# A change to a kernel

A Trainium2 kernel in Tile. Each change is traced through the code before it is run; then its result is given, and at the end why.

## The inputs

From the reference program:

~~~python
D_MODEL = 1024
BATCH = 1
SEQ = 512
DEPTH = 2
N_A_LAYERS = DEPTH // 2
N_B_LAYERS = DEPTH - N_A_LAYERS
CONV_WIDTH = 31
HEAD_DIM = 64
N_HEADS = D_MODEL // HEAD_DIM
N_KV_HEADS = N_HEADS // 4
GROUP = N_HEADS // N_KV_HEADS
WINDOW = 128
BLOCK = 128
N_BUCKETS = 32
MAX_DISTANCE = 128
D_FF = -(-8 * D_MODEL // (3 * 256)) * 256
EPS = 1e-6
NEG_INF = -1e30
kernel_name = "yoco_conformer_swa_sink_hybrid"
_drawn_inputs = setup_inputs
def setup_inputs(seed: int = 0) -> dict:
    key = jax.random.key(seed)
    ks = jax.random.split(key, 24)
    f32 = jnp.float32
    D, HD, KVD = D_MODEL, N_HEADS * HEAD_DIM, N_KV_HEADS * HEAD_DIM
    nrm = lambda k, shape, scale: jax.random.normal(k, shape, f32) * scale
    gain = lambda k, shape: 1.0 + 0.05 * jax.random.normal(k, shape, f32)
    return {
        "x": jax.random.normal(ks[0], (BATCH, SEQ, D), f32),
        "norm_mix": gain(ks[1], (DEPTH, D)),
        "norm_ffn": gain(ks[2], (DEPTH, D)),
        "conv_w_pw1": nrm(ks[3], (N_A_LAYERS, D, 2 * D), D ** -0.5),
        "conv_b_pw1": nrm(ks[4], (N_A_LAYERS, 2 * D), 0.02),
        "conv_w_dw": nrm(ks[5], (N_A_LAYERS, CONV_WIDTH, D), CONV_WIDTH ** -0.5),
        "conv_b_dw": nrm(ks[6], (N_A_LAYERS, D), 0.02),
        "conv_ln_g": gain(ks[7], (N_A_LAYERS, D)),
        "conv_ln_b": nrm(ks[8], (N_A_LAYERS, D), 0.02),
        "conv_w_pw2": nrm(ks[9], (N_A_LAYERS, D, D), D ** -0.5),
        "conv_b_pw2": nrm(ks[10], (N_A_LAYERS, D), 0.02),
        "norm_kv": gain(ks[11], (D,)),
        "w_kv": nrm(ks[12], (D, 2 * KVD), D ** -0.5),
        "w_q": nrm(ks[13], (N_B_LAYERS, D, HD), D ** -0.5),
        "w_o": nrm(ks[14], (N_B_LAYERS, HD, D), HD ** -0.5),
        "sinks": nrm(ks[15], (N_B_LAYERS, N_HEADS), 0.5),
        "rel_bias": nrm(ks[16], (N_BUCKETS, N_HEADS), 0.5),
        "ffn_w_up": nrm(ks[17], (DEPTH, D, 2 * D_FF), D ** -0.5),
        "ffn_w_down": nrm(ks[18], (DEPTH, D_FF, D), D_FF ** -0.5),
        "norm_final": gain(ks[19], (D,)),
    }
def setup_inputs(seed=0):
    import zlib
    import numpy as np
    out = dict(_drawn_inputs(seed))
    spreads = {}
    factors = {'conv_b_pw1': 3.659, 'conv_ln_b': 4.162, 'norm_kv': 4.739, 'sinks': 8.0}
    for name, (base, spread) in spreads.items():
        noise = np.random.default_rng([zlib.crc32(name.encode()), seed]).standard_normal(out[name].shape)
        drawn = base * np.exp(spread * noise) if base else spread * noise
        out[name] = __import__('jax').numpy.asarray(drawn.astype(out[name].dtype))
    for name, factor in factors.items():
        out[name] = (out[name] * factor).astype(out[name].dtype)
    return out
~~~

## The kernel

This version passes the check below. Parts that the changes do not touch are left out, as marked.

~~~python
from contextlib import ExitStack, nullcontext
import numpy as np
import concourse.bass as bass
import concourse.tile as tile
from concourse import mybir
from concourse.masks import make_identity
from concourse._compat import with_exitstack
F32 = mybir.dt.float32
F32R = mybir.dt.float32r
AF = mybir.ActivationFunctionType
ALU = mybir.AluOpType
PSUM = bass.MemoryType.PSUM
DRAM = bass.MemoryType.DRAM
P = 128
D = 1024
S = 512
FF = 2816
KT = D // P
FT = FF // P
TAPS = 31
PAD = TAPS - 1
NH = 16
HD = 64
NBLK = S // P
BAND = 2 * P
NBUCKET = 32
EPS = 1e-6
# ... lines 28 to 37 stand in the diff
ROUND_COLS = [4 * sum(ROUNDS[:ct]) for ct in range(KT + 1)]
Q_HEADS = [g * 8 + s * 4 + j for g in range(2) for j in range(4) for s in range(2)]
HEAD_COLS = np.concatenate([np.arange(h * HD, (h + 1) * HD) for h in Q_HEADS])
PARAM_COLS = {}
_c = 0
for _n, _k in (("mix0", 8), ("mix1", 8), ("ffn0", 8), ("ffn1", 8), ("b1", 16), ("bdw", 8),
               ("lng", 8), ("lnb", 8), ("b2", 8), ("kv", 8), ("fin", 8)):
    PARAM_COLS[_n] = _c
    _c += _k
NPARAM = _c
def chunk_plan():
    plan = []
    def pw1():
        plan.extend(("pw1", ct, half) for ct in range(KT) for half in range(2))
    def pw2():
        for g in range(2):
            for kp in range(KT // 2):
                plan.append(("pw2", kp, g))
    def ups(layer, lo, hi):
        for pair in range(lo, hi):
            if pair >= PLAIN[layer]:
                plan.extend(("prod", layer, pair, j) for j in range(7))
                continue
            for half in range(2):
                for which in range(2):
# ... lines 63 to 70 stand in the diff
                plan.append(("down", layer, kp, g))
    pw1()
    pw2()
    for part in HALVES0:
        ffn(0, *part)
    for part in range(2):
        for half in range(2):
            plan.append(("kv", part, half))
    for quarter in range(4):
        for half in range(2):
            plan.append(("q", half, quarter))
    for part in range(2):
        for g in range(2):
            for kp in range(2):
                plan.append(("o", part * 2 + kp, g))
    for part in HALVES1:
        ffn(1, *part)
    ups(1, *LAST)
    for kp in range(*LAST):
        for g in range(2):
            plan.append(("down", 1, kp, g))
    return plan
PLAN = chunk_plan()
CHUNKS = [c for c in dict.fromkeys(PLAN) if "prod" not in c[0]]
CHUNKS += [("up", layer, pair, half, which) for layer in range(2) for pair in range(PLAIN[layer], FT // 2)
           for which in range(2) for half in range(2)]
CHUNKS += [("dn", layer, key, half, which) for _, layer, key, j in (c for c in PLAN if c[0] == "dprod") if j == 0
           for which in range(2) for half in range(2)]
CHUNK_AT = {c: i for i, c in enumerate(CHUNKS)}
def lay_weights(w):
    out = np.zeros((len(CHUNKS), P, 1024), np.float32)
    q = w["w_q"][0][:, HEAD_COLS]
    o = w["w_o"][0][HEAD_COLS, :]
    for i, c in enumerate(CHUNKS):
# ... lines 105 to 117 stand in the diff
        else:
            src = {"pw2": w["conv_w_pw2"][0], "o": o}.get(c[0])
            if src is None:
                src = w["ffn_w_down"][c[1]]
            kp, g = c[-2], c[-1]
            t = src[kp * 256:(kp + 1) * 256, g * 512:(g + 1) * 512].reshape(2, P, 512)
        out[i, :, 0:t.shape[0] * t.shape[2]] = t.transpose(1, 0, 2).reshape(P, -1)
    return out
def lay_rounds(w):
    taps = w["conv_w_dw"][0].reshape(TAPS, KT, 4, 32)
    t = np.empty((4, 32, ROUND_COLS[-1]), np.float32)
    for ct, r in enumerate(ROUNDS):
        j = TAPS - N_DIAG[ct] - 4 * r
        part = taps[j:j + 4 * r, ct].reshape(r, 4, 4, 32)
        t[:, :, ROUND_COLS[ct]:ROUND_COLS[ct + 1]] = part.transpose(1, 3, 2, 0).reshape(4, 32, 4 * r)
    return t.reshape(P, -1)
def lay_params(w):
    vecs = {
# ... lines 136 to 139 left out
        "b2": w["conv_b_pw2"][0], "kv": w["norm_kv"], "fin": w["norm_final"],
    }
    return np.concatenate([vecs[n].reshape(-1, P) for n in PARAM_COLS]).T.copy()
def band_onehot():
    dist = np.arange(128)
    half = NBUCKET // 2
# ... lines 146 to 155 left out
def hybrid_trunk(ctx: ExitStack, tc: tile.TileContext, xT, W, prm_in, wdw_in, rnd_in, sinks, relb, onehot, fin, out):
    nc = tc.nc
    cpool = ctx.enter_context(tc.tile_pool(name="const", bufs=1))
    quads = ctx.enter_context(tc.tile_pool(name="quads", bufs=11))
    wpool = ctx.enter_context(tc.tile_pool(name="wts", bufs=4))
    tmp = ctx.enter_context(tc.tile_pool(name="tmp", bufs=5))
    small = ctx.enter_context(tc.tile_pool(name="small", bufs=4))
    ps = ctx.enter_context(tc.tile_pool(name="ps", bufs=8, space=PSUM))
    dpool = ctx.enter_context(tc.tile_pool(name="dram", bufs=1, space=DRAM))
    ctr = [0]
    def uid(s):
        ctr[0] += 1
        return f"{s}{ctr[0]}"
    def bank():
        return ps.tile([P, 512], F32, tag="bank", name=uid("bank"))
    def quad(dt=F32R):
        return quads.tile([P, 4, 512], dt, tag="quad", name=uid("quad"))
    def temp():
        return tmp.tile([P, 512], F32, tag="tmp", name=uid("tmp"))
    def f32(ap):
        return ap.bitcast(F32)
# ... lines 177 to 183 stand in the diff
    def width(i):
        return N_DOWN * 256 if PLAN[i][0] == "dprod" else 1024
    def load_block(i):
        kind, layer, key, j = PLAN[i]
        if j == 0:
            four[kind, layer, key] = str_pool[0].tile([P, 3, 1024], F32, tag="blocks", name=uid("blocks"))
        if j < 2:
            w = width(i)
# ... lines 192 to 198 stand in the diff
            if j:
                nc.sync.dma_start(f[:, 2, 0:w], part(1, 1))
    def block(i):
# ... lines 202 to 208 stand in the diff
            return a12
        if j == 2:
# ... lines 211 to 218 stand in the diff
        while stream["dma"] < min(len(PLAN), upto):
            i = stream["dma"]
            kind, j = PLAN[i][0], PLAN[i][-1]
            if "prod" in kind:
                if str_pool[0] is None or j == 0 and block_until[-2] >= stream["split"]:
                    return
# ... lines 225 to 231 stand in the diff
                stream["dma"] += 1
                continue
            if raw_until[-4] >= stream["split"]:
                return
            raw_until.append(i)
            r = wpool.tile([P, 1024], F32, tag="raw", name=uid("raw"), bufs=4)
            nc.sync.dma_start(r, W[CHUNK_AT[PLAN[i]]])
            raws[i] = r
            stream["dma"] += 1
# ... lines 241 to 247 stand in the diff
            split_chunk(i)
    def split_chunk(i):
        r = block(i) if "prod" in PLAN[i][0] else raws.pop(i)
        w = width(i)
        stream["split"] = i + 1
        hi = wpool.tile([P, 1024], F32R, tag="whi", name=uid("whi"))[:, 0:w]
        lo = wpool.tile([P, 1024], F32R, tag="wlo", name=uid("wlo"))[:, 0:w]
        with ExitStack() as hold:
            for ins in held[0]:
                hold.enter_context(tc.issue_after(ins))
            done = (nc.scalar.copy(hi, r).ins, lo_engine[0].tensor_sub(lo, r, f32(hi)).ins)
        splits[i] = (hi, lo)
        return done
    class Turn:
        last = None
        def __call__(self, op, *args, **kw):
            with tc.issue_after(self.last) if self.last is not None else nullcontext():
                self.last = op(*args, **kw).ins
    jobs, background, rate, seen = [], [], [0], [0]
    def job(gen, *points):
        jobs.append([gen, points, 0])
    def due_at(points, g):
        for (g0, n0), (g1, n1) in zip(points, points[1:]):
# ... lines 271 to 273 left out
    def pace():
        g = seen[0] = seen[0] + 1
        for j in list(jobs):
            while j[2] < due_at(j[1], g):
# ... lines 278 to 281 left out
    def tick(n):
        while n > 0 and background:
            if next(background[0], "end") == "end":
                background.pop(0)
            else:
                n -= 1
    def flush():
        for j in jobs:
            for _ in j[0]:
                pass
        jobs.clear()
        tick(1 << 30)
    due = [0.0]
    def get(*key):
        advance()
        pace()
        due[0] += rate[0]
        tick(int(due[0]))
        due[0] -= int(due[0])
        i = stream["use"]
        assert PLAN[i] == key, (PLAN[i], key)
        stream["use"] += 1
        hi, lo = splits.pop(i)
        n = {"pw1": 4, "kv": 4, "up": 4, "q": 4, "prod": 4, "dprod": N_DOWN}.get(key[0], 2)
        sh = dict(a=n)
        return tuple(w.rearrange("p (a b) -> p a b", **sh) for w in (hi, lo))
# ... lines 308 to 315 left out
    def mm3(out, w, x, start, stop, **kw):
        nc.tensor.matmul(out, w[0], x[0], start=start, stop=False, **kw)
        nc.tensor.matmul(out, w[0], x[1], start=False, stop=False, **kw)
        nc.tensor.matmul(out, w[1], x[0], start=False, stop=stop, **kw)
# ... lines 320 to 325 left out
    HALF = (slice(0, 256), slice(256, 512))
# ... lines 327 to 337 left out
    for i in range(2):
        early.append(tuple(wpool.tile([P, 1024], dt, tag=tag, name=uid(tag), **kw) for dt, tag, kw in
# ... lines 340 to 358 left out
    idle = bank()
    for _ in range(N_WARM):
# ... lines 361 to 369 left out
    def col(name, i):
        c = PARAM_COLS[name] + i
        return prm[:, c:c + 1]
    class Rms:
# ... lines 374 to 378 left out
        def add(self, t, eng=nc.gpsimd, own=False):
            sq = temp()
            if own:
                eng.tensor_mul(sq, t, t)
            else:
                nc.scalar.square(sq, t)
            if eng in self.acc:
                eng.tensor_add(sq, self.acc[eng], sq)
            self.acc[eng] = sq
        def step1(self):
# ... lines 389 to 392 left out
            parts = [(i, a) for a in self.acc.values() for i in range(NBLK)]
            for n, (i, a) in enumerate(parts):
                self.matmul(st[:, i:i + 1], a[:, i * P:(i + 1) * P], ones_c, start=n == 0, stop=n == len(parts) - 1)
            ms = small.tile([P, 4], F32, tag="ms", name=uid("ms"))
            self.had = nc.vector.tensor_scalar(ms, st[:, 0:4], 1.0 / D, EPS, op0=ALU.mult, op1=ALU.add).ins
            self.rs = small.tile([P, 4], F32, tag="rs", name=uid("rs"))
            nc.gpsimd.tensor_tensor(self.rs, ms, mhalf, op=ALU.pow)
# ... lines 400 to 411 left out
    def new_bc():
        return tmp.tile([P, 512], F32, tag="rsbc", name=uid("rsbc"), bufs=1)
    def split_scaled(dst, src, g):
        nc.scalar.mul(dst[0], src, g)
        nc.vector.scalar_tensor_tensor(dst[1], src, g, f32(dst[0]), op0=ALU.mult, op1=ALU.subtract)
    def split(dst, src):
        nc.scalar.copy(dst[0], src)
        nc.vector.tensor_sub(dst[1], src, f32(dst[0]))
    def cut(pair, tok):
        return pair[0][:, tok], pair[1][:, tok]
    def down_group(keys, act_of):
        banks = [bank() for _ in range(4)]
        last = len(keys) - 1
        for ci, (key, kts) in enumerate(keys):
            whi, wlo = get(*key)
            order = [(k, m) for k in range(2) for m in range(4)]
            if ci == last:
                order = [(k, m) for m in range(4) for k in range(2)]
            for k, m in order:
# ... lines 431 to 442 stand in the diff
                t = h[g * 4 + m]
                nc.vector.tensor_add(t, banks[m], t)
                if on_h is not None:
                    on_h(g * 4 + m)
    def halves(t):
        return t.rearrange("p (m s) -> p m s", m=2)
    class Rights:
        SLOT = (0, 1, 2, 4, 5, 3, 6)
        def __init__(self):
            self.hi, self.lo = [], []
        def add(self):
            for t in (self.hi, self.lo):
                if len(t) < N_DOWN - 1:
                    q = quads.tile([P, 8, 256], F32R, tag="quad", name=uid("quad"))
                else:
                    q = hid_pool[0].tile([P, 8, 256], F32R, tag="hid", name=uid("hid"))
                t.append(q)
        def put(self, slot, src):
            n = src.shape[1]
            split(tuple(t[-1][:, slot:slot + n, :] for t in (self.hi, self.lo)), src)
        def finish(self, b1, b2):
            self.add()
# ... lines 465 to 468 left out
            nc.vector.scalar_tensor_tensor(b2[:, 0], t[:, 0], -1.0, b2[:, 1], op0=ALU.mult, op1=ALU.subtract)
            self.put(2, b2)
            self.put(4, t)
            nc.vector.scalar_tensor_tensor(b1[:, 1], b2[:, 0], -1.0, b1[:, 1], op0=ALU.mult, op1=ALU.subtract)
            self.put(6, b1[:, 1:2])
        def factor(self, j, k):
            return tuple(t[k][:, self.SLOT[j], :] for t in (self.hi, self.lo))
    def down_prod(layer, lo, hid, on_h):
        last = N_DOWN - 1
        for ms in range(2):
            a, b, c = (bank() for _ in range(3))
            def rows(half, tok):
                return hT[:, 4 * half + 2 * ms:4 * half + 2 * ms + 2, tok]
            def add(half, tok, src, op=ALU.add):
                t = rows(half, tok)
                nc.vector.tensor_tensor(t, t, src.rearrange("p (m s) -> p m s", m=2), op=op)
            def product(j, w, dst, ks, first, stop):
                order = [(k, m) for m in range(2) for k in ks] if len(ks) > 1 else [(k, m) for k in ks for m in range(2)]
                for n, (k, m) in enumerate(order):
                    sl = slice(m * P, (m + 1) * P)
                    mm3(dst[:, m * 256:(m + 1) * 256], (w[0][:, k, sl], w[1][:, k, sl]), hid.factor(j, k),
# ... lines 490 to 506 stand in the diff
            add(0, HALF[1], c)
            if on_h is not None:
                for m in range(2):
                    on_h(2 * ms + m)
            whole(6, a, False, True)
            add(1, HALF[0], a, ALU.subtract)
            if on_h is not None:
                for m in range(2):
                    on_h(4 + 2 * ms + m)
    def ffn_up(layer, lo, hi, xg, rms):
        hid = Act(2 * (hi - lo))
        def evac(pair, banks):
            rs_bc = rms.step2()
            for m in range(2):
                t1, t2 = temp(), temp()
                nc.vector.tensor_mul(t1, banks[m], rs_bc)
                nc.scalar.activation(t1, t1, AF.Silu)
                nc.vector.tensor_mul(t2, banks[2 + m], rs_bc)
                nc.gpsimd.tensor_mul(t2, t1, t2)
                split(hid[2 * (pair - lo) + m], t2)
        for pair in range(lo, hi):
            banks = [bank() for _ in range(4)]
            for half in range(2):
                for which in range(2):
                    whi, wlo = get("up", layer, pair, half, which)
                    order = [(k, m) for k in range(4) for m in range(2)]
                    if half == 1:
                        order = [(k, m) for m in range(2) for k in range(4)]
                    for k, m in order:
                        sl = slice(m * P, (m + 1) * P)
                        mm3(banks[which * 2 + m], (whi[:, k, sl], wlo[:, k, sl]), xg[half * 4 + k],
                            half == 0 and k == 0, half == 1 and k == 3)
                    if half == 0 and which == 1:
                        rms.step1()
            evac(pair, banks)
        return hid
    def right_factors(row, x):
        tiles = [str_pool[0].tile([P, 3, 1024], F32, tag="blocks", name=uid("blocks")) for _ in range(2)]
        b = [[t[:, n] for n in range(2)] for t in tiles]
        t3 = tiles[0][:, 2]
        def parts(j, src, sign=1):
            hi, lo = quad_of(j)
            if sign > 0:
                nc.scalar.copy(hi, src)
                nc.vector.tensor_sub(lo, src, f32(hi))
            else:
                nc.scalar.mul(hi, src, -1.0)
                nc.vector.scalar_tensor_tensor(lo, src, -1.0, f32(hi), op0=ALU.mult, op1=ALU.subtract)
        def quad_of(j):
            q = quads.tile([P, 2, 4, 256], F32R, tag="quad", name=uid("quad"))
            x[j] = q
            return tuple(q[:, n].rearrange("p k s -> p (k s)") for n in range(2))
        def rows(half):
            for k in range(4):
                i = half * 4 + k
                dst = tiles[half][:, 0:2].rearrange("p j (k s) -> p j k s", k=4)[:, :, k, :]
                row(i, dst)
                if k % 2:
                    yield
        (b11, b12), (b21, b22) = b
        yield from rows(0)
        parts(0, b11)
        yield
        yield from rows(1)
        parts(1, b21)
        yield
        nc.vector.tensor_sub(t3, b22, b12)
        nc.vector.tensor_sub(b12, b11, b12)
        yield
        nc.vector.tensor_add(b11, b22, b12)
        parts(2, b11, -1)
        yield
        parts(3, b12)
        yield
        parts(4, t3)
        yield
        parts(5, b22)
        yield
        nc.vector.tensor_sub(b21, b11, b21)
        parts(6, b21)
        yield
    def ffn_prod(layer, lo, hi, xs, rights=None):
        hid = Act(2 * (hi - lo)) if rights is None else rights
        for pair in range(lo, hi):
            a, b, c = (bank() for _ in range(3))
            g1, g2 = temp(), temp()
            def hidden(u, g, tok):
                nc.vector.scalar_tensor_tensor(g, u, -1.0, g, op0=ALU.mult, op1=ALU.mult)
                if rights is not None:
                    return
                i = 2 * (pair - lo)
                split(tuple(q[:, i % 4:i % 4 + 2, tok] for q in hid.q[i // 4]), halves(g))
            def product(j, dst, first, last):
                whi, wlo = get("prod", layer, pair, j)
                x = xs[j]
                for n, (k, m) in enumerate((k, m) for m in range(2) for k in range(4)):
                    sl = slice(m * P, (m + 1) * P)
                    mm3(dst[:, m * 256:(m + 1) * 256], (whi[:, k, sl], wlo[:, k, sl]), (x[:, 0, k, :], x[:, 1, k, :]),
                        first and n == 0, last and n == 7, skip_group_check=True)
            def copied(src):
                t = temp()
                nc.scalar.copy(t, src)
                return t
            product(0, a, True, False)
            nc.scalar.copy(g1, a)
            product(1, b, True, True)
            nc.vector.tensor_add(g1, b, g1)
            nc.scalar.activation(g1, g1, AF.Silu)
            product(2, a, False, False)
            nc.scalar.copy(g2, a)
            product(3, c, True, False)
            t3 = copied(c)
            product(4, a, False, False)
            nc.vector.tensor_add(t3, a, t3)
            product(5, c, False, True)
            nc.vector.tensor_add(g2, c, g2)
            nc.scalar.activation(g2, g2, AF.Silu)
            hidden(t3, g2, HALF[1])
            product(6, a, False, True)
            hidden(a, g1, HALF[0])
            if rights is not None:
                rights.finish(halves(g1), halves(g2))
        return hid
    class Next:
# ... lines 631 to 633 left out
        def on_h(self, i):
# ... lines 635 to 648 left out
    with conv_stage:
# ... lines 650 to 670 left out
        x = Act(KT)
        y = four_by()
        slots = four_by()
# ... lines 674 to 680 left out
        tables = [quads.tile([P, 64, 32], F32, tag="quad", name=uid("tables")) for _ in range(2)]
        sel3 = cv.tile([P, 3], F32, tag="sel", name="sel", bufs=1)
# ... lines 683 to 685 left out
        nc.vector.scalar_tensor_tensor(sel, ident[:, 64:128:32], 1.0 / D, sel, op0=ALU.mult, op1=ALU.add)
        def next_of(kind, tiles):
            used[kind] += 1
            return tiles[used[kind] % len(tiles)]
        acts, dves = Turn(), Turn()
        weights_of = {}
        for ct, r in enumerate(ROUNDS):
            at = ROUND_COLS[ct] - ROUND_COLS[ct // 4 * 4]
            weights_of[ct] = tables[ct // 4][:, at:at + 4 * r, :]
        def round_weights(cts, after=None):
            for ct in cts:
                at, n = ROUND_COLS[ct], 4 * ROUNDS[ct]
                with tc.issue_after(after) if after is not None else nullcontext():
                    after = nc.vector.tensor_mul(weights_of[ct], eye.unsqueeze(1).to_broadcast([P, n, 32]),
                                                 rnd[:, at:at + n].unsqueeze(2).to_broadcast([P, n, 32])).ins
            return after
        for k in range(KT):
            g = col("mix0", k)
            acts(nc.scalar.mul, x[k][0], h[k], g)
            dves(nc.vector.scalar_tensor_tensor, x[k][1], h[k], g, f32(x[k][0]), op0=ALU.mult, op1=ALU.subtract)
            for i, a, b in {0: ((0, 0, 256),), 1: ((0, 256, 512),), 2: ((0, 512, 1024),),
                            4: ((1, 0, 256),), 5: ((1, 256, 512),), 6: ((1, 512, 1024),)}.get(k, ()):
# ... lines 708 to 713 stand in the diff
        rms0 = Rms(new_bc(), in_turn)
        total = None
        for k in range(KT):
            sq = temp()
            acts(nc.scalar.square, sq, h[k])
            if total is not None:
                dves(nc.vector.tensor_add, sq, total, sq)
            total = sq
            if k == 2:
                held[0] = (acts.last, dves.last)
                acts.last, dves.last = split_chunk(2)
        rms0.acc[nc.vector] = total
        held[0] = (acts.last, dves.last)
        split_limit[0] = 5
        copies = Turn()
        class Conv:
# ... lines 730 to 735 left out
            def project(self, inside):
                ct = self.ct
                self.lin, self.gt = bank(), bank()
                for half in range(2):
                    whi, wlo = get("pw1", ct, half)
                    order = [(k, w) for k in range(4) for w in (1, 0)]
                    if half:
                        order = [(k, w) for w in (1, 0) for k in range(4)] if ct else order
                    for n, (k, w) in enumerate(order):
                        sl = slice(w * P, (w + 1) * P)
                        mm3_in_turn((self.lin, self.gt)[w], (whi[:, k, sl], wlo[:, k, sl]), x[half * 4 + k],
                                    half + k == 0, half == 1 and k == 3)
                        inside(half, n)
            def gate(self):
                ct = self.ct
                rs_bc = rms0.step2()
                a = self.a = cv.tile([P, PAD + S], F32, tag="apad", name=uid("apad"), bufs=3)
# ... lines 753 to 755 left out
                gated = nc.scalar.activation(sig, sig, AF.Sigmoid, bias=col("b1", KT + ct)).ins
# ... lines 757 to 761 left out
                row = PAD + S
# ... lines 763 to 782 left out
            def rounds(self, half=None):
                if not self.n_diag:
                    self.c = bank()
                tok, c = (slice(0, S), self.c) if half is None else (HALF[half], self.c[half])
# ... lines 787 to 794 left out
            def products(self):
                ct, acc = self.ct, None
                for j in range(self.nd, self.j0):
                    pr = next_of(0, slots)
                    src = self.a[:, j:j + S]
# ... lines 800 to 808 left out
            def taps(self):
                ct, nd, c = self.ct, self.nd, bank()
                for i in range(nd):
                    src, to = self.a[:, i:i + S], y[ct] if i == nd - 1 else c
# ... lines 813 to 818 left out
            def last(self):
# ... lines 820 to 834 left out
        def sums(*cts):
            if st[0] is None:
                st[0] = bank()
            src = []
            for i in cts:
                sq = next_of(1, sqs)
                nc.scalar.square(sq, y[i])
                src += [y[i], sq]
            for n, t in enumerate(src):
                in_turn(st[0][n * 32:(n + 1) * 32, :], ones32, t, start=cts[0] == 0, stop=cts[0] == KT - 2 - n // 2 * 2)
        def idle(n):
            t = bank()
            for _ in range(n):
                in_turn(t, ones_m, y[0], start=True, stop=True)
# ... lines 849 to 855 left out
        def last_sums(b, c, half):
            tok = HALF[half]
            halves_turn(nc.vector.tensor_copy, y[KT - 1][:, tok], c[half])
            sq = next_of(1, sqs)
            silu_after.append(nc.scalar.square(sq[:, tok], c[half]).ins)
            for i, t in enumerate((y[KT - 1], sq)):
                for n in range(2 * half, 2 * half + 2):
                    in_turn(b[:, 2 * n + i:2 * n + i + 1], t[:, n * P:(n + 1) * P], inv_d, start=False,
                            stop=i == 1 and n == NBLK - 1)
        halves_turn, silu_after = Turn(), []
        def scales(b):
            with tc.issue_after(silu_after[-1]):
                nc.scalar.activation(warm, warm, AF.Silu)
            dve = Turn()
            mv, m2, var, rr = (small.tile([P, 4], F32, tag=n, name=uid(n)) for n in ("mv", "m2", "var", "rr"))
            dve(nc.vector.tensor_copy, mv, b[:, 0:8:2])
            dve(nc.vector.tensor_mul, m2, mv, mv)
# ... lines 873 to 879 stand in the diff
        def inside(ct):
            def at(half, n):
                if ct == 1 and (half, n) == (0, 5):
                    rms0.step1()
                    round_weights((0, 1, 2, 3), rms0.had)
                if ct == 1 and (half, n) == (1, 1):
                    rms0.step2()
                    convs[0].gate()
                    split_limit[0] = 2 * KT
                    held[0] = (convs[0].gated,)
# ... lines 890 to 892 left out
                if half == 1 and n == 7 and ct == 2:
                    convs[0].rounds()
                    convs[0].last()
                if half == 0 and n == 7 and 3 <= ct < KT - 2:
                    convs[ct - 2].rounds()
                    convs[ct - 2].last()
# ... lines 899 to 902 left out
                        table_rows()
                    if ct == 4:
                        shift_rows()
                    if ct in (5, 6):
                        sums(2 * ct - 10, 2 * ct - 9)
            return at
        table_in()
        for ct, c in enumerate(convs):
# ... lines 911 to 918 stand in the diff
        split_limit[0] = 1 << 30
        held[0] = (tapped.last, convs[KT - 2].joined)
        advance()
        end = convs[KT - 1]
        end.diagonals()
        sums(KT - 4, KT - 3)
        sums(KT - 2)
        b = None
        for half in range(2):
            end.rounds(half)
            end.join(half)
            b = means() if b is None else b
            last_sums(b, end.c, half)
        pm, prs = scales(b)
        z = Act(KT)
        dve, act, ts = Turn(), Turn(), [temp() for _ in range(KT)]
        for i in range(KT):
            t, ln = ts[i], dict(scale=col("lng", i), bias=col("lnb", i))
# ... lines 937 to 946 left out
        dve(nc.vector.tensor_sub, z[KT - 1][1], ts[KT - 1], f32(z[KT - 1][0]))
    def pw2(z, nxt):
        for g in range(2):
            banks = down_group([(("pw2", kp, g), 2 * kp) for kp in range(KT // 2)], lambda kt: z[kt])
            for m in range(4):
                i = g * 4 + m
                nc.vector.scalar_tensor_tensor(h[i], banks[m], col("b2", i), h[i], op0=ALU.add, op1=ALU.add)
                nxt.on_h(i)
    attn = ExitStack()
    def open_blocks():
        blocks = ExitStack()
        str_pool[0] = blocks.enter_context(tc.tile_pool(name="blocks", bufs=2))
        hid_pool[0] = blocks.enter_context(tc.tile_pool(name="hid", bufs=2))
        dma_ahead[0] = 9
        return blocks
    def close_blocks(blocks):
        blocks.close()
        str_pool[0] = hid_pool[0] = None
        dma_ahead[0] = 6
    blocks = open_blocks()
    def read_bias():
        for p in range(0, P, 16):
            yield
            nc.sync.dma_start(bias[p:p + 16, :, :],
                              bass.AP(tensor=fd.tensor, offset=fd.offset + 127 - p,
                                      ap=[[NH * 3 * P - 1, 16], [3 * P, NH], [1, BAND]]))
    def factors(gain, n, x):
        for _ in range(4):
            yield
        rs2 = n.rms.step2().rearrange("p (j s) -> p j s", j=2)
        def row(i, dst):
            nc.vector.scalar_tensor_tensor(dst, h[i].rearrange("p (j s) -> p j s", j=2), col(gain, i), rs2,
                                           op0=ALU.mult, op1=ALU.mult)
        yield from right_factors(row, x)
    def ffn_parts(layer, parts, n, on_h=None):
        gain = n.gains[0]
# ... lines 983 to 989 stand in the diff
            ffn_part(layer, part, right, None, on_h if part == parts - 1 else None)
        return right
    n0 = Next(("ffn0",))
    pw2(z, n0)
    nxt = Next(("kv", "mix1"))
    if True:
        ffn_parts(0, 4, n0, nxt.on_h)
        close_blocks(blocks)
        bias = attn.enter_context(tc.tile_pool(name="table", bufs=1)).tile([P, NH, BAND], F32, tag="bias", name="bias")
        job(read_bias(), (seen[0], 0), (seen[0] + 4, 9))
        at = attn.enter_context(tc.tile_pool(name="attn", bufs=2))
        x, rms = nxt.x, nxt.rms
        background.append(nxt.later())
        rate[0] = 2
        xkv = x["kv"]
        kq = quads.tile([P, 2, 2, 512], F32R, tag="quad", name="kq")
        vq = quads.tile([P, 4, 2, 2, HD], F32, tag="quad", name=uid("vq"))
        kb = [bank() for _ in range(2)]
        for half in range(2):
            whi, wlo = get("kv", 0, half)
# ... lines 1010 to 1023 stand in the diff
                        half == 0 and k == 0, half == 1 and k == 3)
            if half == 0:
                rs_bc = rms.step2()
                rs = rms.rs
                for m in range(2):
                    t = temp()
                    nc.vector.tensor_mul(t, kb[m], rs_bc)
                    split((kq[:, 0, m, :], kq[:, 1, m, :]), t)
        flush()
        rate[0] = 0
# ... lines 1034 to 1038 left out
        def query(gp, jp, on_step=None):
            qs[gp, jp] = None
            banks = [bank() for _ in range(2)]
            for half in range(2):
                whi, wlo = get("q", half, 2 * gp + jp)
                order = [(k, m) for k in range(4) for m in range(2)]
                if half == 1:
                    order = [(k, m) for m in range(2) for k in range(4)]
                for n, (k, m) in enumerate(order):
                    sl = slice(m * P, (m + 1) * P)
                    mm3_in_turn(banks[m], (whi[:, k, sl], wlo[:, k, sl]), xq[half * 4 + k], half == 0 and k == 0, half == 1 and k == 3)
                    if half == 1 and k == 3:
# ... lines 1051 to 1054 left out
                        split((qs[gp, jp][:, m, :], qs[gp, jp][:, 2 + m, :]), t)
                    if n == 2 and on_step is not None:
                        on_step()
        class Unit:
# ... lines 1059 to 1105 left out
            def values(self):
# ... lines 1107 to 1115 left out
                hi, lo = (os_[gp, jp][:, 2 * a:2 * a + 2, self.qt] for a in range(2))
                src = po.rearrange("p (j q) -> p j q", j=2)
# ... lines 1118 to 1140 left out
        for part in range(2):
            for g in range(2):
                chunks = [get("o", part * 2 + kp, g) for kp in range(2)]
                for ms in ((0, 1), (2, 3)):
                    banks = {m: bank() for m in ms}
                    order = [(kt, m) for kt in range(4) for m in ms]
                    for n, (kt, m) in enumerate(order):
                        sl = slice(m * P, (m + 1) * P)
# ... lines 1149 to 1159 left out
    blocks = open_blocks()
    right = ffn_parts(1, len(HALVES1), nxt)
    hid = ffn_prod(1, *LAST, right)
    close_blocks(blocks)
    res = ctx.enter_context(tc.tile_pool(name="res", bufs=2))
    gain = res.tile([P, D], F32, tag="gain", name="gain", bufs=1)
    nc.sync.dma_start(gain, fin.to_broadcast([P, D]))
    chunks = {}
    class Block:
# ... lines 1169 to 1177 left out
        def down(self, kp, g):
            if (kp, g) not in chunks:
                chunks[kp, g] = get("down", 1, kp, g)
            whi, wlo = chunks[kp, g]
# ... lines 1182 to 1208 left out
    pairs = range(*LAST)
# ... lines 1210 to 1225 left out
def kernel(**inputs):
# ... lines 1227 to 1242 left out
    args = [nc.dram_tensor(n, a.shape, mybir.dt.from_np(a.dtype), kind="ExternalInput").ap()
            for n, a in arrays.items()]
    args.append(nc.dram_tensor("out_0_dram", (S, D), F32, kind="ExternalOutput").ap())
# ... lines 1246 to 1249 left out
~~~

## The check

Each version is built for the chip and then run in the instruction-level simulator with its race detector on. The run must end, and the outputs must be finite and agree with the reference within bounds. A version can fail by a data race, a semaphore race, a deadlock, NaN or inf, wrong values, a read of memory that it has not written, or a refusal by the build. The simulator fills memory that was never written with NaN and refuses most reads of bytes that still belong to an earlier tile. Tile gives a tile its slot at its first write; tiles of one tag take their slots in the order in which the code first writes them, while other ready work may be reordered; a deadlock over slots is found when the kernel is built.

## Change 1, to the kernel above

~~~diff
--- before.py
+++ after.py
@@ -28,10 +28,12 @@
 NEG = -1e30
 N_WARM = 9
 HALVES0 = ((0, 2), (2, 5), (5, 8), (8, 11))
-HALVES1 = ((0, 2), (2, 5), (5, 8), (8, 9))
+HALVES1 = ((0, 3), (3, 6), (6, 9))
 PLAIN = (2, 2)
 LAST = (9, 11)
 N_DOWN = 3
+D_ORDER = (0, 1, 3, 2, 4, 5, 6)
+KV_ORDER = (0, 1, 4, 5, 2, 3, 6, 7)
 ROUNDS = (3, 4, 3, 4, 3, 4, 4, 5)
 N_DIAG = (0, 0, 0, 0, 0, 0, 0, 4)
 N_DVE = (9, 8, 9, 8, 9, 8, 8, 4)
@@ -63,8 +65,8 @@
                     plan.append(("up", layer, pair, half, which))
     def ffn(layer, lo, hi):
         ups(layer, lo, hi)
-        if hi - lo == N_DOWN:
-            plan.extend(("dprod", layer, (lo, ms), j) for ms in range(2) for j in range(7))
+        if lo:
+            plan.extend(("dprod", layer, (lo, ms), j) for ms in range(2) for j in D_ORDER)
             return
         for g in range(2):
             for kp in range(lo, hi):
@@ -105,13 +107,14 @@
         if c[0] == "pw1":
             t = w["conv_w_pw1"][0].reshape(2, 4, P, 2, KT, P)[c[2], :, :, :, c[1]].reshape(4, P, 2 * P)
         elif c[0] in ("kv", "up", "q"):
+            order = KV_ORDER if c[0] == "kv" else range(KT)
             if c[0] == "q":
                 src, half, col = q, c[1], c[2] * 256
             elif c[0] == "kv":
                 src, half, col = w["w_kv"], c[2], c[1] * 256
             else:
                 src, half, col = w["ffn_w_up"][c[1]], c[3], c[4] * FF + c[2] * 256
-            t = src[half * 512:(half + 1) * 512, col:col + 256].reshape(4, P, 256)
+            t = src.reshape(KT, P, -1)[list(order[half * 4:half * 4 + 4]), :, col:col + 256]
         elif c[0] == "dn":
             (lo, ms), half, which = c[2:]
             t = w["ffn_w_down"][c[1]].reshape(FT // 2, 2, P, 2, 2, 256)[lo:lo + N_DOWN, half, :, which, ms]
@@ -177,7 +180,7 @@
     stream = {"dma": 0, "split": 0, "use": 0}
     raws, splits = {}, {}
     str_pool, hid_pool = [None], [None]
-    SPLIT_AHEAD, dma_ahead = 3, [6]
+    split_ahead, dma_ahead = [3], [6]
     lo_engine = [nc.vector]
     split_limit, held = [2 * KT], [()]
     four = {}
@@ -192,7 +195,7 @@
             def part(half, which):
                 return W[CHUNK_AT[{"prod": "up", "dprod": "dn"}[kind], layer, key, half, which]][:, 0:w]
             f = four[kind, layer, key]
-            r = raws[i] = wpool.tile([P, 1024], F32, tag="raw", name=uid("raw"), bufs=4)
+            r = four[kind, layer, key, j] = wpool.tile([P, 1024], F32, tag="raw", name=uid("raw"), bufs=4)
             nc.sync.dma_start(r[:, 0:w], part(j, 0))
             nc.sync.dma_start(f[:, j, 0:w], part(0, 1))
             nc.gpsimd.dma_start(f[:, j, 0:w], part(1 - j, 1 - j), accum_op=ALU.add)
@@ -202,7 +205,7 @@
         kind, layer, key, j = PLAN[i]
         w = width(i)
         s1, s3, a22 = (four[kind, layer, key][:, n, 0:w] for n in range(3))
-        a11, a12 = raws[i - j][:, 0:w], raws[i - j + 1][:, 0:w] if j else None
+        a11, a12 = (four[kind, layer, key, n][:, 0:w] if (kind, layer, key, n) in four else None for n in range(2))
         if j == 0:
             return a11
         if j == 1:
@@ -211,8 +214,6 @@
             nc.vector.tensor_add(a11, s1, a11)
             nc.vector.tensor_add(a12, a12, a11)
             return a11
-        if j == 6:
-            raws.pop(i - 6), raws.pop(i - 5)
         return (s1, s3, a12, a22)[j - 3]
     raw_until, block_until = [-1] * 4, [-1] * 2
     def load(upto):
@@ -225,7 +226,7 @@
                 if j < 2:
                     if raw_until[-4] >= stream["split"]:
                         return
-                    raw_until.append(i + (2, 4)[j])
+                    raw_until.append(i + (3, 4)[j])
                 if j == 0:
                     block_until.append(i + 6)
                 load_block(i)
@@ -241,7 +242,7 @@
     def advance():
         u = stream["use"]
         load(u + dma_ahead[0])
-        while stream["split"] < min(len(PLAN), u + SPLIT_AHEAD, split_limit[0]):
+        while stream["split"] < min(len(PLAN), u + split_ahead[0], split_limit[0]):
             i = stream["split"]
             if i >= stream["dma"]:
                 return
@@ -431,12 +432,17 @@
                 sl = slice(m * P, (m + 1) * P)
                 mm3(banks[m], (whi[:, k, sl], wlo[:, k, sl]), act_of(kts + k), ci == 0 and k == 0, ci == last and k == 1)
         return banks
-    def ffn_part(layer, part, xg, rms=None, on_h=None):
+    def ffn_part(layer, part, xg, rms=None, on_h=None, right=None):
         lo, hi = (HALVES0, HALVES1)[layer][part]
-        if hi - lo == N_DOWN:
+        if lo:
             down_prod(layer, lo, ffn_prod(layer, lo, hi, xg, Rights()), on_h)
             return
-        hid = ffn_prod(layer, lo, hi, xg) if rms is None else ffn_up(layer, lo, hi, xg, rms)
+        plain = PLAIN[layer]
+        hids = [ffn_up(layer, lo, plain, xg, rms)]
+        if hi > plain:
+            flush()
+            hids.append(ffn_prod(layer, plain, hi, right))
+        hid = [t for pairs, n in zip(hids, (plain - lo, hi - plain)) for t in (pairs[i] for i in range(2 * n))]
         for g in range(2):
             banks = down_group([(("down", layer, kp, g), 2 * (kp - lo)) for kp in range(lo, hi)], lambda kt: hid[kt])
             for m in range(4):
@@ -490,17 +496,17 @@
                         first and n == 0, stop and n == len(order) - 1, skip_group_check=True)
             def whole(j, dst, first, stop):
                 product(j, get("dprod", layer, (lo, ms), j), dst, range(N_DOWN), first, stop)
-            w0, w1 = (get("dprod", layer, (lo, ms), j) for j in range(2))
-            product(0, w0, a, range(last), True, False)
-            product(1, w1, b, range(last), True, False)
-            product(0, w0, a, [last], False, False)
-            add(0, HALF[0], a)
-            product(1, w1, b, [last], False, True)
-            add(0, HALF[0], b)
+            split_ahead[0] = 2
+            parts = [(j, get("dprod", layer, (lo, ms), j), dst) for j, dst in zip(D_ORDER[:3], (a, b, c))]
+            split_ahead[0] = 3
+            for ks in (range(last), [last]) if ms == 0 else (range(N_DOWN),):
+                for (j, w, dst), half, tok, op in zip(parts, (0, 0, 1), (HALF[0], HALF[0], HALF[1]),
+                                                      (ALU.add, ALU.add, ALU.subtract)):
+                    product(j, w, dst, ks, ks[0] == 0, j == 1 and ks[-1] == last)
+                    if ks[-1] == last:
+                        add(half, tok, dst, op)
             whole(2, a, False, False)
             add(0, HALF[1], a)
-            whole(3, c, True, False)
-            add(1, HALF[1], c, ALU.subtract)
             whole(4, a, False, False)
             add(1, HALF[1], a, ALU.subtract)
             whole(5, c, False, True)
@@ -708,6 +714,8 @@
                 r, hi, lo = (t[:, a:b] for t in early[i])
                 acts(nc.scalar.copy, hi, r)
                 dves(nc.vector.tensor_sub, lo, r, f32(hi))
+            if k in (1, 3):
+                dves.last = round_weights((4, 5, 6) if k == 1 else (7,), dves.last)
         for i in range(2):
             splits[i] = early[i][1:]
         load(4)
@@ -873,7 +881,6 @@
             dve(nc.vector.scalar_tensor_tensor, var, b[:, 1:8:2], EPS, m2, op0=ALU.add, op1=ALU.subtract)
             nc.gpsimd.tensor_tensor(rr, var, mhalf, op=ALU.pow)
             pm = spread(mv, in_turn)
-            idle(1)
             prs = spread(rr, in_turn)
             idle(2)
             return pm, prs
@@ -911,8 +918,6 @@
             c.project(inside(ct))
             if ct:
                 c.begin()
-            if ct == 1:
-                round_weights((4, 5, 6, 7), c.gated)
         for c in convs[KT - 4:KT - 1]:
             c.rounds()
             c.last()
@@ -983,7 +988,7 @@
         right = {}
         background.append(factors(gain, n, right))
         rate[0] = 1.5
-        ffn_part(layer, 0, n.x[gain], n.rms)
+        ffn_part(layer, 0, n.x[gain], n.rms, right=right)
         flush()
         rate[0] = 0
         for part in range(1, parts):
@@ -1010,14 +1015,14 @@
             for k in range(4):
                 for m in range(2):
                     sl = slice(m * P, (m + 1) * P)
-                    mm3(kb[m], (whi[:, k, sl], wlo[:, k, sl]), xkv[half * 4 + k],
+                    mm3(kb[m], (whi[:, k, sl], wlo[:, k, sl]), xkv[KV_ORDER[half * 4 + k]],
                         half == 0 and k == 0, half == 1 and k == 3)
         rms.step1()
         vb = [bank() for _ in range(4)]
         for half in range(2):
             whi, wlo = get("kv", 1, half)
             for k in range(4):
-                xh, xl = xkv[half * 4 + k]
+                xh, xl = xkv[KV_ORDER[half * 4 + k]]
                 for n in range(4):
                     ts = slice(n * P, (n + 1) * P)
                     mm3(vb[n][:, 0:256], (xh[:, ts], xl[:, ts]), (whi[:, k, :], wlo[:, k, :]),
~~~

### Trace

1. Hunks in order.
- Constants: `HALVES1` becomes (0,3),(3,6),(6,9); `D_ORDER` and `KV_ORDER` are new.
- `ffn` plan: every part with `lo` gets dprod chunks in `D_ORDER`.
- `lay_weights`: kv rows are laid in `KV_ORDER`.
- `SPLIT_AHEAD` becomes the mutable `split_ahead`.
- `load_block`/`block`: raw tiles are kept in `four` instead of `raws`; `raw_until` takes i+3 for j=0.
- `ffn_part`: mixes `ffn_up` for plain pairs with `ffn_prod` for the rest, with `flush()` between.
- `down_prod`: three products are interleaved on banks a, b, c.
- Conv stage: `round_weights` for columns 4 to 7 moves earlier; one `idle(1)` goes.
- `ffn_parts` passes `right`; kv indexes `xkv` by `KV_ORDER`.

2. Plan against code. Layer 1 part 0 is `ups(1,0,3)`: pairs 0 and 1 are below `PLAIN[1]`=2 and give 8 `up` chunks; pair 2 gives 7 `prod` chunks; then 6 `down` chunks. `ffn_part` consumes 8 ups, then 7 prods, then g × kp 0..2. The asserts in `get` hold. Layer 0 part 0 keeps 8 ups and 4 downs. All parts with nonzero `lo` have three pairs, which matches N_DOWN.

3. `D_ORDER` in `block`. Positions are j=0,1,3,2,4,5,6. At j=3 `s1` is returned unmodified; at j=2 `a11` becomes s1+a11 and then a12 is updated. Neither printed add writes s1, so reading s1 first is sound for them. The last read of a11 is at position 3 (i+3), and a12's at position 5, which is 1+4. For prod order, a11 ends at position 2, so i+3 is merely conservative. The lookup `(kind, layer, key, n) in four` gives None for a12 only while the raw tile of j=1 is not loaded; at j=0 a12 is not used.

4. Three held chunks in `down_prod`. whi and wlo have 4 slots. On entry at u, split stands at u+2. With `split_ahead` 2, gets u, u+1, u+2 raise split to u+2, u+3, u+4, so chunks u..u+3 are live: four. The next get at u+3 splits up to u+6, but all three products are emitted before it. Banks: product 0 starts a, 1 starts b, 3 starts c, each at ks[0]==0. The [last] pass has ks[0]=2 and starts nothing. Only b stops there; a and c go on through 2, 4, 6 and 5. The signs match the removed adds.

5. kv. `order[half*4:half*4+4]` picks row tiles 0,1,4,5, then 2,3,6,7; both users index `xkv[KV_ORDER[half * 4 + k]]`. Weights and activations agree.

6. `ffn_part` list. `hids` holds 4 entries from pairs 0 and 1, and 2 from pair 2; flattened, kts = 2*(kp-lo) gives 0, 2, 4. Does `right` exist by then? `flush()` drains `factors` before `ffn_prod` reads `xs[j]`, so Python keys are present.

7. What about the `blocks` slots? The pool is `tile_pool(name="blocks", bufs=2)`. `right_factors` needs two tiles at once: `tiles[0]` and `tiles[1]` are both read to the end (`b22 - b12`, then `b11 - b21`). The stream needs one tile per prod group, first written by the DMA in `load_block` at j=0. The question is which comes first in code order, now that prod begins at index 8 instead of 12.

8. Stream side, indices counted from the first `up` of layer 1. On entering `advance` at use u, split is u+2. A raw load needs `raw_until[-4] < split`, so index i needs i-4 < u+2, i.e. i ≤ u+5.
- u=0: loads reach 5; u=1: 6; u=2: 7.
- u=3: index 8 has j=0, raw_until[-4]=4 < 5, upto=12, and the `block_until` entries belong to layer 0. `str_pool[0]` is open. `load_block(8)` runs and its DMAs write the first `blocks` tile.

The printed `load` has no test for the two tiles of `right_factors`.

9. Background side: rate 1.5, and `tick` runs after `advance()` in each get. Starting from due 0, the cumulative steps are 1, 3, 4, 6, 7, 9. Steps 1 to 4 are bare yields. Step 5 writes `tiles[0]`, at get 3, after that get's `load_block(8)`. Step 7 is `parts(0, b11)`; step 8 starts `rows(1)` and writes `tiles[1]`, at get 5. A leftover fraction in `due` moves step 8 to get 4 at the earliest. Anything already queued in `background` only delays it. So `tiles[1]` is third in tag order in every case.

10. Who frees a slot for `tiles[1]`? `tiles[0]` does not: `b12`, `b11` and `t3` are read after `rows(1)`. The stream tile stays live until the split of j=6 (index 14), which reads `a22`, i.e. `f[:, 2]`. That split needs a whi slot; with 4 slots, chunk 14 waits for chunk 10. Chunk 10 is read by `product(2, a, ...)`, whose operand is `xs[2]`, written by `parts(2, b11, -1)` after `tensor_add(b11, b22, b12)`. `b22` lies in `tiles[1]`. The circle closes: tiles[1] → stream block → split 14 → whi of chunk 10 → product 2 → x[2] → tiles[1]. `flush()` does not help, since it only emits instructions that need the missing slot.

11. The same count for the old layout: prod begins at 12, loadable at u=7, while `tiles[1]` is first written by get 5. Both factor tiles precede the stream tile, which waits for their release; no circle. Layer 0 still has this layout. The fault is specific to layer 1's new part 0.

12. Remaining places. `round_weights` at k=1 and 3 writes the tables from `eye` and `rnd`; their setup lines are left out, and the chain passes through `dves.last`. Dropping `idle(1)` removes a bank tile with no printed reader. The hid quads of part 0 grow by one pair; `Act` is not printed, so that total cannot be formed.

13. Weighing: the reordered weights, banks and whi counts close. The slot order of `blocks` in layer 1 part 0 does not, and it depends on code order rather than timing. The forecast is a slot deadlock, expected to be found when the kernel is built, before any values are compared.

Verdict before the run: it deadlocks (chance of passing: 9 in 100).

### Result

The version deadlocked.

~~~text
DeadlockException: Deadlock detected!
Tile blocks975_7135 (needed by I-7224, InstTensorScalarPtr from kernel.py::983) is waiting for a slot of tag 'blocks' of pool 'blocks' (bufs=2); all of that tag's slots are held by blocks969_7119, blocks974_7134.
Tile raw1023_7479 (needed by I-7480, InstDMACopy from kernel.py::239) is waiting for a slot of tag 'raw' of pool 'wts' (bufs=4); all of that tag's slots are held by raw1012_7355, raw1017_7418, raw984_7184, raw993_7283.
Tile whi1020_7449 (needed by I-7451, InstTensorCopy from kernel.py::259) is waiting for a slot of tag 'whi' of pool 'wts' (bufs=4); all of that tag's slots are held by whi1013_7359, whi1015_7388, whi1018_7420, whi994_7285.
If the tiles on a line above must be live at the same time, raise bufs= for their tag or give some of them another tag.
  line 1251, in kernel: with tile.TileContext(nc, schedule_with_timeline_sim=True) as tc:
~~~

## Trying a fix

Steps 8 to 10 found the circle: blocks969 is the stream tile, blocks974 and blocks975 are `tiles`. By the name counts it closes one chunk earlier: chunk 13's whi1020 waits for whi994 of chunk 9, whose product reads `x[1]` from blocks975. The `prod` load must follow the factors.

~~~diff
--- before.py
+++ after.py
@@ -222,5 +222,5 @@
             kind, j = PLAN[i][0], PLAN[i][-1]
             if "prod" in kind:
-                if str_pool[0] is None or j == 0 and block_until[-2] >= stream["split"]:
+                if str_pool[0] is None or kind == "prod" and background or j == 0 and block_until[-2] >= stream["split"]:
                     return
                 if j < 2:
~~~

Both factor tiles are now written before any `prod` stream tile, and their release needs no `prod` chunk. `flush()` empties `background` before the first `prod` get, whose `advance` then loads and splits chunks 8 to 10. Layer 0 loads later too, but also behind a flush. Risk: the quads, seven factors and two times two hidden ones, likely fill all 11 once the inputs are freed, and `Act` is not printed. A pass is more likely than not. Chance of passing: 76 in 100.

The patched version passed the check.

The pass confirms that the gate removes the circle and that the quads suffice; the patched version was not run on a chip. It puts the `prod` loads later in code order than needed, in layer 0 too, whose order was sound. "The `prod` load must follow the factors" is too strong: following the first write of `tiles[1]` would do. The chunk numbers read off the name counts are likely, resting partly on left-out lines.

## Why change 1 failed

The rule that decides the case is that a tile takes its slot at its first write, and that tiles of one tag are first written in code order; it comes from the stated check. With 'blocks' at bufs=2, `tiles[0]` and `tiles[1]` are both needed before the factors can finish. Before the change the first `prod` index was 12, loadable at use 7, after both factor tiles had been written, so only the stream tile had to wait.

On a chip. The build stops while the instructions are being ordered, so no program exists and nothing reaches a chip.

The trace in hindsight. Steps 8 to 10 decided it, and they hold. Step 10's link, chunk 14 behind chunk 10 and `xs[2]`, is valid; the link that the message likely shows, chunk 13 behind chunk 9 and `xs[1]`, closes first. Step 11 holds too: with prod at index 12 the factor tiles come first. Step 12 rested on left-out lines for `eye`, `rnd` and `Act`; the patched version leaves those parts unchanged and passes, so they do not fail the check. No second fault showed.

To carry over. When a change moves a streamed group earlier in the plan, recount the first-write order of every tag that it shares with other code, background work included. Then follow what the release of each held slot waits for, and see whether the chain comes back to the tile that is waiting for a slot.
